# A change to a kernel

A Trainium2 kernel in raw Bass. Each change is traced through the code before it is run; then its result is given, and at the end why.

## The inputs

From the reference program:

~~~python
D_MODEL = 1024
BATCH = 1
SEQ = 256
DEPTH = 2
HEAD_DIM = 64
ROT_DIM = HEAD_DIM // 4
ROPE_THETA = 500000.0
EPS = 1e-6
NEG = -1e30
FORCE_SCORE = 1e9
Q_BLOCK = 128
DSA_HEADS = 8
DSA_WIDTH = DSA_HEADS * HEAD_DIM
DSA_KV_RANK = 128
IDX_HEADS = 4
IDX_DIM = 64
DSA_TOPK_MAX = 256
POOL_GROUPS = 4
POOL_WINDOWS = (2, 4, 8, 16)
POOL_WIDTH = 512
POOL_GDIM = POOL_WIDTH // POOL_GROUPS
NSA_HEADS = 8
NSA_KV_HEADS = 2
NSA_REP = NSA_HEADS // NSA_KV_HEADS
NSA_WIDTH = NSA_HEADS * HEAD_DIM
NSA_KV_COLS = 2 * NSA_KV_HEADS * HEAD_DIM
CMP_LEN = 32
CMP_STRIDE = 16
CMP_HIDDEN = 128
SEL_BLOCK = 64
SEL_N = 8
WINDOW = 256
D_FF = 2816
IN_SPLITS = (
    DSA_WIDTH,
    DSA_KV_RANK,
    IDX_HEADS * IDX_DIM,
    IDX_DIM,
    IDX_HEADS,
    POOL_WIDTH,
    NSA_WIDTH,
    NSA_KV_COLS,
    NSA_KV_COLS,
    NSA_KV_COLS,
    NSA_HEADS * 3,
    3 * D_MODEL,
)
N_IN = sum(IN_SPLITS)
kernel_name = "hybrid_dsa_pool_nsa_macaron"
_drawn_inputs = setup_inputs
def setup_inputs(seed: int = 0) -> dict:
    key = jax.random.key(seed)
    ks = jax.random.split(key, 32)
    def nrm(k, shape, scale):
        return jax.random.normal(k, shape, jnp.float32) * scale
    def gain(k, shape):
        return 1.0 + 0.05 * jax.random.normal(k, shape, jnp.float32)
    L, D, F = DEPTH, D_MODEL, D_FF
    start = jax.random.randint(ks[1], (BATCH, 1), 0, 1024)
    positions = (start + jnp.arange(SEQ, dtype=jnp.int32)[None, :]).astype(jnp.int32)
    return {
        "x": nrm(ks[0], (BATCH, SEQ, D), 1.0),
        "positions": positions,
        "ffn1_norm": gain(ks[2], (L, D)),
        "ffn1_gate": nrm(ks[3], (L, D, F), D ** -0.5),
        "ffn1_up": nrm(ks[4], (L, D, F), D ** -0.5),
        "ffn1_down": nrm(ks[5], (L, F, D), F ** -0.5),
        "mix_norm": gain(ks[6], (L, D)),
        "w_in": nrm(ks[7], (L, D, N_IN), D ** -0.5),
        "dsa_kv_norm": gain(ks[8], (L, DSA_KV_RANK)),
        "dsa_w_ukv": nrm(ks[9], (L, DSA_KV_RANK, 2 * HEAD_DIM), DSA_KV_RANK ** -0.5),
        "pool_w": nrm(ks[10], (L, POOL_GROUPS, POOL_GDIM, POOL_GDIM), POOL_GDIM ** -0.5),
        "pool_scale": gain(ks[11], (L, POOL_WIDTH)),
        "nsa_cmp_pos": nrm(ks[12], (L, 2, CMP_LEN, HEAD_DIM), 0.02),
        "nsa_cmp_w1": nrm(ks[13], (L, 2, CMP_LEN * HEAD_DIM, CMP_HIDDEN), (CMP_LEN * HEAD_DIM) ** -0.5),
        "nsa_cmp_w2": nrm(ks[14], (L, 2, CMP_HIDDEN, HEAD_DIM), CMP_HIDDEN ** -0.5),
        "proj_a": nrm(ks[15], (L, DSA_WIDTH, D), DSA_WIDTH ** -0.5),
        "proj_b": nrm(ks[16], (L, POOL_WIDTH, D), POOL_WIDTH ** -0.5),
        "proj_c": nrm(ks[17], (L, NSA_WIDTH, D), NSA_WIDTH ** -0.5),
        "w_out": nrm(ks[18], (L, D, D), D ** -0.5),
        "ffn2_norm": gain(ks[19], (L, D)),
        "ffn2_gate": nrm(ks[20], (L, D, F), D ** -0.5),
        "ffn2_up": nrm(ks[21], (L, D, F), D ** -0.5),
        "ffn2_down": nrm(ks[22], (L, F, D), F ** -0.5),
        "final_norm": gain(ks[23], (D,)),
    }
def setup_inputs(seed=0):
    import zlib
    import numpy as np
    out = dict(_drawn_inputs(seed))
    spreads = {}
    factors = {'dsa_kv_norm': 4.217, 'nsa_cmp_pos': 8.0}
    for name, (base, spread) in spreads.items():
        noise = np.random.default_rng([zlib.crc32(name.encode()), seed]).standard_normal(out[name].shape)
        drawn = base * np.exp(spread * noise) if base else spread * noise
        out[name] = __import__('jax').numpy.asarray(drawn.astype(out[name].dtype))
    for name, factor in factors.items():
        out[name] = (out[name] * factor).astype(out[name].dtype)
    return out
~~~

## The kernel

This version passes the check below. Parts that the changes do not touch are left out, as marked.

~~~python
import math
from contextlib import ExitStack
import numpy as np
import concourse.bass as bass
from concourse import mybir
F32 = mybir.dt.float32
F32R = mybir.dt.float32r
I32 = mybir.dt.int32
ALU = mybir.AluOpType
ACT = mybir.ActivationFunctionType
AX = mybir.AxisListType
P = 128
L, S, D, F = 2, 256, 1024, 2816
TOKS = S // P
KT = D // P
HD, HALF_ROT = 64, 8
EPS = 1e-6
NEG = -1e30
TAKEN = -3e38
THETA = 500000.0
TOPK = min(256, S // 4)
N_CMP = (S - 32) // 16 + 1
WINDOWS = (2, 4, 8, 16)
DMA_SCRATCH = 4096
ALLOCATED = DMA_SCRATCH + 4 * 32
ALIGN = 8192
UNIT = 2048
RING = 3
CREDIT = RING
PARTS = 2
PART = UNIT // PARTS
FCH = 256
FI = F // FCH
FFN_UNITS = 3 * FI
MIX_UNITS = 33
LAYER_UNITS = 2 * FFN_UNITS + MIX_UNITS
assert FFN_UNITS % RING == 0 and MIX_UNITS % RING == 0
PAD_UNITS = RING
C_CKV, C_IK, C_IW, C_GATE = 0, 128, 192, 196
C_S = 220
C_IQ, C_KVC, C_KVS, C_KVW, C_QN, C_QD, C_U = 220, 476, 732, 988, 1244, 1756, 2268
ZC = 2780
Z_CHUNKS = 6
CHUNKS = 12
W_G1, W_GM, W_G2, W_KVG, W_PSC, W_POS = 0, 8, 16, 24, 25, 29
W_UKV, W_POOL, W_W2 = 61, 189, 701
W_SMALL = 829
W1C = 2 * 16 * P
K_ID, K_FREQ = 0, 128
KC_FIRST = K_FREQ + HALF_ROT
K_CB, K_CMPB, K_VALID, K_BAND = (KC_FIRST + o for o in (0, 256, 288, 290))
BAND0 = P + max(WINDOWS)
BANDC = BAND0 + P
KC = K_BAND + len(WINDOWS) * BANDC
def _nsa(qt):
    return [("sel", qt, 0), ("sel", qt, 1), ("win", qt, 0), ("win", qt, 1), ("cmp", qt, 0)]
BATCHES = _nsa(0) + _nsa(1) + [("dsa", qt, g) for qt in range(2) for g in range(2)]
NB = len(BATCHES)
BANK_END = {("nsa", 0): 5, ("nsa", 1): 10, ("dsa", 0): 12, ("dsa", 1): 14}
LEAD = 2
WARM_UP = 16
def keys_of(b):
    kind, qt, _ = BATCHES[b]
    return N_CMP if kind == "cmp" else P * (qt + 1)
def heads_of(b):
    return 8 if BATCHES[b][0] == "cmp" else 4
def turns_of(b):
    kind, qt, _ = BATCHES[b]
    if kind == "cmp":
        return [[(h, 0) for h in range(grp, 8, 2)] for grp in range(2)]
    return [[(h, kb) for h in (0, 2, 1, 3)] for kb in range(qt + 1)]
def turn_names(b):
    return [f"p{b}_{j}" for j in range(len(turns_of(b)))]
def turn_order():
    names = ["ckv", "kv", "ik", "iq", "kd", "kvc", "ksw", "qn0", "qn1", "hid", "qd0", "qd1", "gelt", "cmpo"]
    extra = {0: ["band0"], 1: ["band1"], 2: ["yb0"], 3: ["yb1"]}
    for k in range(12):
        names += turn_names(k) + extra.get(k, [])
    names += turn_names(12) + turn_names(13) + ["mg0", "mg1", "mg2", "mg3"]
    return names
TURNS = turn_order()
TURN_AT = {n: i for i, n in enumerate(TURNS)}
PER_BANK = [len(TURNS[0::2]), len(TURNS[1::2])]
def trunk(nc, x_in, pos_in, stream, small_in, w1_in, const_in, final_in, out):
    ctx = ExitStack()
    with ctx:
        def sb(name, shape, dt=F32):
            return ctx.enter_context(nc.sbuf_tensor(name, shape, dt))
        def sem(name):
            return ctx.enter_context(nc.semaphore(name))
# ... lines 91 to 102 left out
        gates = sb("gates", [P, TOKS, 3 * D])
        gain = z[:, 0, 0:D]
# ... lines 105 to 127 left out
        sm = sb("sm", [P, 1024])
        probs = [sb("probs0", [P, 1024]), sb("probs1", [P, 1024])]
        pT = sb("pT", [P, 8, P])
        work = sb("work", [P, TOKS, S])
        top8 = sb("top8", [P, TOKS, 8])
        trig = sb("trig", [P, 2, TOKS, 16])
        cos16, sin16 = trig[:, 0], trig[:, 1]
        rot = sb("rot", [P, 2, TOKS, 8, 16])
        stat = sb("stat", [P, 64])
        ss, ms, msh, rs, t0, t1, rs_half, rs_sq = (stat[:, 2 * i : 2 * i + 2] for i in range(8))
        sskv, kms, kmsh, rkv, kt0, kt1 = (stat[:, 16 + 2 * i : 18 + 2 * i] for i in range(6))
        unread = stat[:, 28:29]
        posf = stat[:, 30:32]
        negmax = stat[:, 32:40]
        rowmax = stat[:, 40:48]
        sums = [stat[:, 48 + 8 * i : 56 + 8 * i] for i in range(2)]
        sig = sb("sig", [P, TOKS, 24])
        fac = sb("fac", [P, 8])
        windows = sm[:, :].rearrange("p (y k g n) -> p y k g n", y=2, k=16, g=2)
        ROWS = 2 * 16
        hid_v, hid_t, hid_odd = (oacc[0 : 2 * ROWS, P * i : P * (i + 1)] for i in range(3))
        gelT = oacc[:, 0 : 2 * ROWS].rearrange("p (y n) -> p y n", y=2)
        kcT = sb("kcT", [P, 16])
        vc = ikd[:, 0, :, :]
        posi = sb("posi", [P, TOKS], I32)
        ang = rot[:, 0, :, :, :].rearrange("p t h d -> p (t h d)")[:, 0 : 5 * 16].rearrange("p (s t f) -> p s t f", s=5, t=TOKS)
        def bank(name):
            return ctx.enter_context(nc.psum_tensor(name, [P, 512], F32))
        G = [bank("G0"), bank("G1")]
        T = [bank("T0"), bank("T1")]
        SC = [bank("SC0"), bank("SC1")]
        O = [bank("O0"), bank("O1")]
        ACC = [[SC[0], SC[1]], [O[0], O[1]]]
# ... lines 161 to 168 left out
        small_in_sem = sem("small_in_sem")
        w1_in_sem = sem("w1_in_sem")
        final_in_sem = sem("final_in_sem")
        x_up = sem("x_up")
# ... lines 173 to 175 left out
        squares_done = sem("squares_done")
# ... lines 177 to 195 left out
        negmax_done = sem("negmax_done")
        exp_done = sem("exp_done")
        weighed = sem("weighed")
        roped = sem("roped")
        kv_squares = sem("kv_squares")
        gate_tanh = sem("gate_tanh")
        shifted = sem("shifted")
        windows_done = sem("windows_done")
        gelu_inner = sem("gelu_inner")
        gelu_tanh = sem("gelu_tanh")
        gelu_done = sem("gelu_done")
        merged_done = sem("merged_done")
        out_ready = sem("out_ready")
        out_sent = sem("out_sent")
        dve_step = sem("dve_step")
        pool_step = sem("pool_step")
        block = ctx.enter_context(nc.Block())
        class Steps:
            def __init__(self, eng, s):
                self.eng, self.s, self.n = eng, s, 0
            def restart(self):
                self.eng.sem_clear(self.s)
                self.n = 0
            def then(self, ins, between=None):
                ins.then_inc(self.s, 1)
                self.n += 1
                if between:
                    between()
                self.eng.wait_ge(self.s, self.n)
        def filled(l, name):
            return l * len(TURNS) + TURN_AT[name] + 1
        def wait_drained(eng, l, *names, opening=None):
            last = [0, 0]
            for i in map(TURN_AT.get, names):
                last[i % 2] = max(last[i % 2], i // 2 + 1)
            if opening is not None:
                i = TURN_AT[opening]
                last[i % 2] = max(last[i % 2], i // 2)
            for b in range(2):
                if last[b]:
                    eng.wait_ge(t_drained[b], l * PER_BANK[b] + last[b])
        def turn_bank(name):
            return T[TURN_AT[name] % 2]
        def mark_drained(ins, name):
            ins.then_inc(t_drained[TURN_AT[name] % 2], 1)
        def ffn_base(l, occ):
            return l * LAYER_UNITS + occ * (FFN_UNITS + MIX_UNITS)
        def mix_base(l):
            return l * LAYER_UNITS + FFN_UNITS
        def unit_value(l, n):
            return l * LAYER_UNITS + n + 1 + CREDIT
        def part_value(n, part, base=0):
            return base * PARTS + (n * PARTS + part + 1 + CREDIT * PARTS)
        OPENING = [(0, 0), (1, 0), (0, 1), (1, 1)]
        def wait_g(eng, l, f):
            if f == 1 or f % 2 == 0 and f != 2:
                eng.wait_ge(g_filled, l * 20 + (f + 1) // 2 + 1)
            else:
                n = 0 if f == 2 else f - 1 if f < 24 else 23 + (f - 25) // 2 if f < 36 else 30 + (f - 37)
                eng.wait_ge(unit_used, unit_value(l, FFN_UNITS + n))
        BY_HALF = [(0, 0), (1, 0), (0, 1), (1, 1)]
        def lift_of(l, which):
            return l * 3 + which
        def after(l, occ):
            return (l + 1, 0) if occ else (l, 1)
        LIFT_GAIN = [W_G1, W_GM, W_G2]
        LIFT_LEAD = [3, 11, 3]
        LIFT_NEEDS = [[1, 2, 3, 4], [1, 2, 3, 4], [1, 3, 3, 4]]
        MERGED_ORDER = BY_HALF
        @block.sync
        def _(sp):
            def load_unit(j, n):
                sp.dma_start(raw[j][:, :], stream[n, :, :].rearrange("u p n -> p (u n)")).then_inc(raw_in[j], 16)
            x_v = x_in.rearrange("(t p) d -> p t d", p=P)
            sp.dma_start(x[:, 0, :], x_v[:, 0, :]).then_inc(x_in_sem[0], 16)
            sp.dma_start(const[:, 0:KC_FIRST], const_in[:, 0:KC_FIRST]).then_inc(first_const_in_sem, 16)
            load_unit(0, slice(0, 1))
            sp.dma_start(small[:, :], small_in[0, :, :]).then_inc(small_in_sem, 16)
            load_unit(1, slice(1, 2))
            sp.dma_start(x[:, 1, :], x_v[:, 1, :]).then_inc(x_in_sem[1], 16)
            load_unit(2, slice(2, 3))
            sp.dma_start(const[:, KC_FIRST:KC], const_in[:, KC_FIRST:KC]).then_inc(const_in_sem, 16)
            n_units = L * LAYER_UNITS + PAD_UNITS
            with sp.Fori(1, n_units // RING) as r:
                for j in range(RING):
                    sp.wait_ge(hi_done, r * RING * PARTS + (j + 1) * PARTS)
                    sp.wait_ge(lo_done, r * RING * PARTS + (j + 1) * PARTS)
                    load_unit(j, bass.ds(r * RING + j, 1))
            for j in range(1, RING):
                sp.wait_ge(raw_in[j], n_units // RING * 16)
            sp.wait_ge(x_up, 4 * (3 * L))
            sp.dma_start(gain, final_in.partition_broadcast(P)).then_inc(final_in_sem, 16)
            out_v = out.rearrange("(t p) d -> p t d", p=P)
            for tok in range(TOKS):
                for half in range(2):
                    sl = slice(half * 512, half * 512 + 512)
                    sp.wait_ge(out_ready, 2 * tok + half + 1)
                    sp.dma_start(out_v[:, tok, sl], x[:, tok, sl]).then_inc(out_sent, 16)
            sp.wait_ge(out_sent, 16 * 2 * TOKS)
        @block.gpsimd
        def _(pool):
            pool.dma_start(posi[:, :], pos_in).then_inc(pos_in_sem, 16)
            for tok in range(TOKS):
                pool.wait_ge(x_in_sem[tok], 16)
                pool.nop().then_inc(x_up, 2)
            steps = Steps(pool, pool_step)
            def series_term(n):
                return (-1.0) ** (n // 2) / float(math.factorial(n))
            def rope(cols, heads, last):
                v = cols.rearrange("p t (h d) -> p t h d", d=HD)
                c = cos16[:, :, :].unsqueeze(2).to_broadcast([P, TOKS, heads, 16])
                s = sin16[:, :, :].unsqueeze(2).to_broadcast([P, TOKS, heads, 16])
                a, b = rot[:, 0, :, 0:heads, :], rot[:, 1, :, 0:heads, :]
                pool.tensor_tensor(a, v[:, :, :, 0:16], c, ALU.mult)
                pool.tensor_tensor(b[:, :, :, 0:8], v[:, :, :, 8:16], s[:, :, :, 0:8], ALU.mult)
                steps.then(pool.tensor_tensor(b[:, :, :, 8:16], v[:, :, :, 0:8], s[:, :, :, 8:16], ALU.mult))
                o = pool.tensor_tensor(v[:, :, :, 0:16], a, b, ALU.add)
                if last:
                    o.then_inc(roped, 1)
                else:
                    steps.then(o)
# ... lines 317 to 352 left out
            for l in range(L):
# ... lines 354 to 376 left out
                for gg in range(4):
                    y_, g = gg // 2, gg % 2
                    for ko in range(2):
                        k = slice(8 * ko, 8 * ko + 8)
                        tokens = kvcT[:, gg, 16 * ko : 16 * ko + 16 * N_CMP].rearrange(
                            "p (n k two) -> p k n two", k=8, two=2)[:, :, :, 0]
                        posn = small[:, W_POS + 16 * y_ + 8 * ko : W_POS + 16 * y_ + 8 * ko + 8]
                        ins = pool.tensor_tensor(
                            windows[:, y_, k, g, 0:N_CMP], tokens, posn.unsqueeze(2).to_broadcast([P, 8, N_CMP]), ALU.add)
                for y_ in range(2):
                    ins = pool.memset(windows[:, y_, :, :, N_CMP:16], 0.0)
                ins.then_inc(windows_done, 1)
                pool.wait_ge(gz_drained, l * 24 + 10)
                pool.wait_ge(roped, l * 8 + 7)
                rope(z[:, :, C_QD : C_QD + 512], 8, True)
                pool.wait_ge(roped, l * 8 + 8)
        @block.scalar
        def _(act):
            def round_unit(s):
                for c in range(0, UNIT, PART):
                    act.activation(whi[s][:, c : c + PART], raw[s][:, c : c + PART], ACT.Copy).then_inc(hi_done, 1)
            def split(l, at, u):
                n = at + u
                s = n % RING
                act.wait_ge(raw_in[s], (l * (LAYER_UNITS // RING) + n // RING + 1) * 16)
                act.wait_ge(unit_used, l * LAYER_UNITS + (n + 1))
                round_unit(s)
            def split_in_loop(l, i, at, u):
                n = at + u
                s = n % RING
                act.wait_ge(raw_in[s], (l * (LAYER_UNITS // RING) + i + n // RING + 1) * 16)
                act.wait_ge(unit_used, l * LAYER_UNITS + i * RING + (n + 1))
                round_unit(s)
            def lift(l, which, tok):
                v = lift_of(l, which)
                if which == 0 and tok == 0:
                    act.wait_ge(small_in_sem, (l + 1) * 16)
                for half in range(2):
                    act.wait_ge(xt_filled, v * 4 + 2 * tok + half + 1)
                    for k in range(4):
                        g = LIFT_GAIN[which] + half * 4 + k
                        act.activation(
                            xhi[:, half * 4 + k, tok * P : (tok + 1) * P], T[half][:, k * P : (k + 1) * P],
                            ACT.Copy, scale=small[:, g : g + 1],
                        ).then_inc(xhi_done, 1)
            def square(v, tok):
                if tok:
                    act.wait_ge(x_up, (v + 1) * 4)
                    act.wait_ge(squares_done, v * 2 + 1)
                act.activation(
                    probs[0][:, :], x[:, tok, :], ACT.Square, accum_out=ss[:, tok : tok + 1]
                ).then_inc(squares_done, 1)
            def ffn(l, occ):
                o = l * 2 + occ
                at = occ * (FFN_UNITS + MIX_UNITS)
# ... lines 432 to 438 left out
                def swish(g, tok, last_unit):
                    if tok:
                        act.wait_ge(unit_used, last_unit + 1 + CREDIT)
                    else:
                        act.wait_ge(gu_filled, g + 1)
                    act.activation(tg[:, tok, :], G[tok][:, 0:FCH], ACT.Tanh, scale=rs_half[:, tok : tok + 1]).then_inc(
                        tanh_done, 1
                    )
                def round_h(n, j, turned):
                    act.wait_ge(ht_filled, n)
                    act.activation(hThi[j].rearrange("p k t -> p (k t)"), turned, ACT.Copy).then_inc(ht_hi_done, 1)
                by_dve = hT.rearrange("p k t -> p (k t)")
                act.wait_ge(rstd_done, lift_of(l, 2 * occ) + 1)
                if occ == 0:
                    act.wait_ge(merged_done, l * 4 + 1)
# ... lines 454 to 457 left out
                else:
                    act.wait_ge(xlo_done, (lift_of(l, 2) + 1) * 16)
                    act.dma_start(
                        small[:, :], small_in[bass.ds(l + 1, 1), :, :].rearrange("l p n -> p (l n)")
                    ).then_inc(small_in_sem, 16)
                swish(o * FI, 0, None)
                split(l, at, 3)
# ... lines 465 to 489 left out
            def mixer(l):
                at = FFN_UNITS
                act.wait_ge(rstd_done, lift_of(l, 1) + 1)
                def drain_z(f):
                    c, tok = OPENING[f] if f < 4 else (f // 2, f % 2)
                    wait_g(act, l, f)
                    lo, hi = (0, C_S) if c == 0 else (C_S + (c - 1) * 512, C_S + c * 512)
                    act.activation(
                        z[:, tok, lo:hi], G[f % 2][:, 0 : hi - lo], ACT.Copy, scale=rs[:, tok : tok + 1]
                    ).then_inc(gz_drained, 1)
                def drain_gate(c, tok):
                    wait_g(act, l, 2 * c + tok)
                    o = (c - Z_CHUNKS) * 512
                    act.activation(
                        gates[:, tok, o : o + 512], G[tok][:, :], ACT.Tanh, scale=rs_half[:, tok : tok + 1]
                    ).then_inc(gz_drained, 1)
                def drain(name, dst, src, **kw):
                    act.wait_ge(t_filled, filled(l, name))
                    mark_drained(act.activation(dst, src, kw.pop("func", ACT.Copy), **kw), name)
                def relu(qt):
                    n = P * (qt + 1)
                    act.wait_ge(s_filled, l * (NB + 2) + qt + 1)
                    if qt:
                        act.wait_ge(index_summed, l * 2 + 1)
                    rl = sm[:, 0 : 4 * n].rearrange("p (a b n) -> p a b n", a=2, b=2)
                    for half in range(2):
                        ins = act.activation(
                            rl[:, :, half, :], SC[half][:, 0 : 2 * n].rearrange("p (a n) -> p a n", a=2),
                            ACT.Relu, scale=1.0 / 16,
                        )
                    ins.then_inc(s_drained, 1)
                def exps(b):
                    n, nh = keys_of(b), heads_of(b)
                    w = 16 if n == N_CMP else n
                    act.wait_ge(negmax_done, l * NB + b + 1)
                    if b >= 2:
                        act.wait_ge(t_filled, filled(l, turn_names(b - 2)[-1]))
                    for hh in range(nh):
                        ins = act.activation(
                            probs[b % 2][:, hh * w : hh * w + n], sm[:, hh * w : hh * w + n], ACT.Exp,
                            scale=0.125, bias=negmax[:, hh : hh + 1], accum_out=sums[b % 2][:, hh : hh + 1],
                        )
                    ins.then_inc(exp_done, 1)
                def drain_probs(b):
                    if b:
                        act.wait_ge(values_done, l * NB + b)
                    rows = N_CMP if BATCHES[b][0] == "cmp" else P
                    for j, name in enumerate(turn_names(b)):
                        n = len(turns_of(b)[j])
                        drain(
                            name, pT[0:rows, 4 * j : 4 * j + n, :].rearrange("p b q -> p (b q)"),
                            turn_bank(name)[0:rows, 0 : n * P],
                        )
                def split_y(name, dst, ks):
                    tok = MERGED_ORDER[int(name[-1])][0]
                    act.wait_ge(t_filled, filled(l, name))
                    act.activation(
                        dst[:, ks : ks + 4, tok * P : (tok + 1) * P],
                        turn_bank(name)[:, :].rearrange("p (k t) -> p k t", k=4), ACT.Copy,
                    ).then_inc(t_hi_done, 1)
                def split_mg(j):
                    split_y(f"mg{j}", xhi, 4 * MERGED_ORDER[j][1])
                def split_o(branch, tok, dst, ks):
                    act.wait_ge(values_done, l * NB + BANK_END[branch, tok])
                    act.activation(
                        dst[:, ks : ks + 4, tok * P : (tok + 1) * P],
                        O[tok][:, :].rearrange("p (k t) -> p k t", k=4), ACT.Copy,
                    ).then_inc(t_hi_done, 1)
# ... lines 558 to 560 left out
                for tok in range(TOKS):
# ... lines 562 to 565 left out
                    ).then_inc(kv_squares, 1)
                act.activation(sig[:, :, :], z[:, :, C_GATE : C_GATE + 24], ACT.Tanh, scale=0.5).then_inc(gate_tanh, 1)
                split(l, at, 3)
                split(l, at, 4)
# ... lines 570 to 600 left out
                act.wait_ge(gelu_inner, l + 1)
                act.activation(hid_t, hid_t, ACT.Tanh, scale=0.7978845608028654).then_inc(gelu_tanh, 1)
                split(l, at, 11)
                drain_z(10)
# ... lines 605 to 665 left out
                split(l, at, 34)
                square(lift_of(l, 2), 0)
                square(lift_of(l, 2), 1)
                lift(l, 2, 1)
                split(l, at, 35)
            act.nop().then_inc(hi_done, CREDIT * PARTS)
            act.wait_ge(raw_in[0], 16)
            act.wait_ge(unit_used, 1)
            round_unit(0)
            for l in range(L):
                ffn(l, 0)
                mixer(l)
                ffn(l, 1)
            for tok in range(TOKS):
                act.wait_ge(x_up, 12 * L + 2 * tok + 2)
                square(3 * L, tok)
            act.wait_ge(small_in_sem, (L + 1) * 16)
        @block.vector
        def _(dve):
            steps = Steps(dve, dve_step)
            def split(l, at, u):
                n = at + u
                for part in range(PARTS):
                    dve.wait_ge(hi_done, part_value(n, part, l * LAYER_UNITS))
                    subtract_hi(n % RING, part)
            def split_in_loop(l, i, at, u):
                n = at + u
                for part in range(PARTS):
                    dve.wait_ge(hi_done, part_value(n, part, l * LAYER_UNITS + i * RING))
                    subtract_hi(n % RING, part)
            def subtract_hi(s, part):
                c = slice(part * PART, (part + 1) * PART)
                dve.tensor_tensor(
                    wlo[s][:, c], raw[s][:, c], whi[s][:, c].bitcast(F32), ALU.subtract
                ).then_inc(lo_done, 1)
            def rsqrt(sumsq, m, mh, r, a, b, n, between=None):
                def then(ins):
                    steps.then(ins, between)
                then(dve.tensor_scalar(m, sumsq, 1.0 / n, EPS, ALU.mult, ALU.add))
                dve.tensor_scalar(r.bitcast(I32), m.bitcast(I32), -0.5, float(0x5F3759DF), ALU.mult, ALU.add)
                then(dve.tensor_scalar(mh, m, -0.5, None, ALU.mult))
                for _ in range(3):
                    then(dve.tensor_tensor(a, r, r, ALU.mult))
                    then(dve.tensor_tensor(b, a, mh, ALU.mult))
                    then(dve.scalar_tensor_tensor(r, b, 1.5, r, ALU.add, ALU.mult))
            def lift_tile(l, which, tok, kt):
                if kt % 4 == 0:
                    dve.wait_ge(xhi_done, lift_of(l, which) * 16 + tok * 8 + kt + 4)
                sl = slice(tok * P, (tok + 1) * P)
                g = LIFT_GAIN[which] + kt
                dve.scalar_tensor_tensor(
                    xlo[:, kt, sl], T[kt // 4][:, kt % 4 * P : (kt % 4 + 1) * P], small[:, g : g + 1],
                    xhi[:, kt, sl].bitcast(F32), ALU.mult, ALU.subtract,
                ).then_inc(xlo_done, 1)
            def lift_first(l, which):
                if which == 0:
                    dve.wait_ge(small_in_sem, (l + 1) * 16)
                for kt in range(KT):
                    lift_tile(l, which, 0, kt)
            def lift_second(l, which):
                steps.restart()
                dve.wait_ge(squares_done, lift_of(l, which) * 2 + 2)
                order = iter([None] * LIFT_LEAD[which] + list(range(KT)))
                def between():
                    kt = next(order, None)
                    if kt is not None:
                        lift_tile(l, which, 1, kt)
                rsqrt(ss, ms, msh, rs, t0, t1, D, between)
                dve.tensor_scalar(rs_half, rs, 0.5, None, ALU.mult)
                dve.tensor_tensor(rs_sq, rs, rs, ALU.mult).then_inc(rstd_done, 1)
                for kt in order:
                    if kt is not None:
                        lift_tile(l, which, 1, kt)
            def ffn(l, occ):
# ... lines 740 to 746 left out
                def swiglu(g, tok, chain):
                    dve.wait_ge(tanh_done, g * 2 + tok + 1)
                    chain(dve.scalar_tensor_tensor(h[:, tok, :], tg[:, tok, :], 1.0, G[tok][:, 0:FCH], ALU.add, ALU.mult))
                    dve.scalar_tensor_tensor(
                        h[:, tok, :], h[:, tok, :], rs_sq[:, tok : tok + 1], G[tok][:, FCH : 2 * FCH], ALU.mult, ALU.mult
                    ).then_inc(h_done, 1)
                def turn_h(g):
                    dve.wait_ge(h_done, g * 2 + 2)
                    blocks = h.rearrange("p t (k c j) -> p t k c j", k=2, c=4)
                    turned = hT.rearrange("p k (t r i) -> p t k r i", t=TOKS, r=4)
                    for r in range(4):
                        for c in range(4):
                            ins = dve.transpose(
                                turned[32 * c : 32 * c + 32, :, :, r, :], blocks[32 * r : 32 * r + 32, :, :, c, :])
                    ins.then_inc(ht_filled, 1)
                def rest_of_h(n, j, turned):
                    dve.wait_ge(ht_hi_done, n)
                    dve.tensor_tensor(
                        hTlo[j].rearrange("p k t -> p (k t)"), turned,
                        hThi[j].rearrange("p k t -> p (k t)").bitcast(F32), ALU.subtract,
                    ).then_inc(ht_lo_done, 1)
                by_dve = hT.rearrange("p k t -> p (k t)")
                def x_update(tok):
                    if tok:
                        dve.wait_ge(unit_used, unit_value(l, at + FFN_UNITS - 1))
                    else:
                        dve.wait_ge(acc_done, o + 1)
                    for half in range(2):
                        sl = slice(half * 512, half * 512 + 512)
                        dve.scalar_tensor_tensor(
                            x[:, tok, sl], ACC[tok][half][:, :], 0.25, x[:, tok, sl], ALU.mult, ALU.add
                        ).then_inc(x_up, 1)
                steps.restart()
                dve.wait_ge(rstd_done, lift_of(l, 2 * occ) + 1)
                swiglu(o * FI, 0, steps.then)
                split(l, at, 3)
# ... lines 783 to 797 left out
                last = FI - 1
                steps.restart()
                dve.wait_ge(ht_filled, o * FI + last)
                swiglu(o * FI + last, 0, steps.then)
                split(l, at, 3 * last + 2)
                swiglu(o * FI + last, 1, steps.then)
                split(l, at, 3 * last + 3)
                rest_of_h(o * FI + FI, 1, T[0][:, :])
                if (l, occ) != (L - 1, 1):
                    m, which = after(l, occ)
                    split(l, at, FFN_UNITS + 1)
                    x_update(0)
                    lift_first(m, which)
                    x_update(1)
                    split(l, at, FFN_UNITS + 2)
                    lift_second(m, which)
                else:
                    x_update(0)
                    x_update(1)
            def mixer(l):
                at = FFN_UNITS
                then = steps.then
                def index_scores(qt):
                    n = P * (qt + 1)
                    dve.wait_ge(s_drained, l * (NB + 2) + qt + 1)
                    w = work[:, qt, 0:n]
                    for hh in range(4):
                        r = sm[:, hh * n : (hh + 1) * n]
                        iw = z[:, qt, C_IW + hh : C_IW + hh + 1]
                        if hh == 0:
                            then(dve.tensor_scalar(w, r, iw, None, ALU.mult))
                        else:
                            ins = dve.scalar_tensor_tensor(w, r, iw, w, ALU.mult, ALU.add)
                            if hh == 3:
                                ins.then_inc(index_summed, 1)
                                dve.wait_ge(index_summed, l * 2 + qt + 1)
                            else:
                                then(ins)
                    then(dve.tensor_tensor(w, w, const[:, K_CB + S - n : K_CB + S], ALU.add))
                def topk_round():
                    for qt in range(2):
                        ins = dve.max(top8[:, qt, :], work[:, qt, 0 : P * (qt + 1)])
                    then(ins)
                    for qt in range(2):
                        w = work[:, qt, 0 : P * (qt + 1)]
                        ins = dve.match_replace(w, top8[:, qt, :], w, TAKEN)
                    then(ins)
                def selection_bias():
                    for qt in range(2):
                        w = work[:, qt, 0 : P * (qt + 1)]
                        ins = dve.tensor_scalar(w, w, 0.5 * TAKEN, NEG, ALU.is_ge, ALU.mult)
                    then(ins)
                    for qt in range(2):
                        n = P * (qt + 1)
                        w = work[:, qt, 0:n]
                        ins = dve.tensor_tensor(w, w, const[:, K_CB + S - n : K_CB + S], ALU.min)
                    then(ins)
# ... lines 855 to 893 left out
                def split_o(n_hi, tok, dst_hi, dst_lo, ks):
                    dve.wait_ge(t_hi_done, l * 10 + n_hi)
                    sl = slice(tok * P, (tok + 1) * P)
                    dve.tensor_tensor(
                        dst_lo[:, ks : ks + 4, sl], O[tok][:, :].rearrange("p (k t) -> p k t", k=4),
                        dst_hi[:, ks : ks + 4, sl].bitcast(F32), ALU.subtract).then_inc(o_drained, 1)
                def split_y(name, n_hi, dst_hi, dst_lo, ks):
                    tok = MERGED_ORDER[int(name[-1])][0]
                    dve.wait_ge(t_hi_done, l * 10 + n_hi)
                    sl = slice(tok * P, (tok + 1) * P)
                    mark_drained(dve.tensor_tensor(
                        dst_lo[:, ks : ks + 4, sl], turn_bank(name)[:, :].rearrange("p (k t) -> p k t", k=4),
                        dst_hi[:, ks : ks + 4, sl].bitcast(F32), ALU.subtract), name)
                def gated(b_, branch, half, tok):
# ... lines 908 to 912 left out
                    total = gates[:, tok, D + half * 512 : D + half * 512 + 512]
                    dve.scalar_tensor_tensor(own, own, 1.0, G[tok][:, :], ALU.add, ALU.mult).then_inc(gp_drained, 1)
                    dve.wait_ge(gp_drained, l * 12 + f - 24 + 1)
                    if b_:
# ... lines 917 to 950 left out
                dve.wait_ge(gelu_tanh, l + 1)
                dve.scalar_tensor_tensor(hid_t, hid_t, 1.0, hid_v, ALU.add, ALU.mult).then_inc(gelu_done, 1)
                mask_and_max(0)
                split(l, at, 12)
# ... lines 955 to 998 left out
                def split_mg(j):
                    split_y(f"mg{j}", 7 + j, xhi, xlo, 4 * MERGED_ORDER[j][1])
# ... lines 1001 to 1009 left out
                split_mg(3)
                def x_update(half, tok):
                    sl = slice(half * 512, half * 512 + 512)
                    wait_g(dve, l, 36 + 2 * half + tok)
                    dve.scalar_tensor_tensor(
                        x[:, tok, sl], G[tok][:, :], 0.5, x[:, tok, sl], ALU.mult, ALU.add
                    ).then_inc(x_up, 1)
                x_update(0, 0)
                split(l, at, 32)
                x_update(0, 1)
                split(l, at, 33)
                x_update(1, 0)
                lift_first(l, 2)
                split(l, at, 34)
                x_update(1, 1)
                lift_second(l, 2)
                split(l, at, 35)
            dve.nop().then_inc(lo_done, CREDIT * PARTS)
            dve.nop().then_inc(merged_done, 1)
            for part in range(PARTS):
                dve.wait_ge(hi_done, part_value(0, part))
                subtract_hi(0, part)
            for l in range(L):
                steps.restart()
                ffn(l, 0)
                mixer(l)
                ffn(l, 1)
            dve.wait_ge(squares_done, 6 * L + 2)
            rsqrt(ss, ms, msh, rs, t0, t1, D)
            dve.wait_ge(final_in_sem, 16)
            for tok in range(TOKS):
                for half in range(2):
                    sl = slice(half * 512, half * 512 + 512)
                    dve.scalar_tensor_tensor(
                        x[:, tok, sl], x[:, tok, sl], rs[:, tok : tok + 1], gain[:, sl], ALU.mult, ALU.mult
                    ).then_inc(out_ready, 1)
        @block.tensor
        def _(pe):
            def mm3(o, ahi, alo, bhi, blo, first, last):
                pe.matmul(o, ahi, bhi, start=first, stop=False)
                pe.matmul(o, ahi, blo, start=False, stop=False)
                return pe.matmul(o, alo, bhi, start=False, stop=last)
            def wait_part(l, n, part):
                pe.wait_ge(lo_done, part_value(n, part, l * LAYER_UNITS))
            def lift(l, which, tok, half):
                v, j = lift_of(l, which), 2 * tok + half
                pe.wait_ge(x_up, v * 4 + LIFT_NEEDS[which][j])
                if tok:
                    pe.wait_ge(xlo_done, v * 16 + 4 * (j - 1))
                for k in range(4):
                    c = half * 512 + k * P
                    ins = pe.transpose(T[half][:, k * P : (k + 1) * P], x[:, tok, c : c + P], ident)
                ins.then_inc(xt_filled, 1)
            def wait_lifted(l, which, tok, kt):
                pe.wait_ge(xlo_done, lift_of(l, which) * 16 + tok * 8 + kt + 1)
            def gemm_half(o, tok, hi, lo, k0, s, n, first, last, unit=None, before=None):
                for k in range(4):
                    if unit and k % 2 == 0:
                        unit(k // 2)
                    if before:
                        before(k0 + k)
                    sl = slice(tok * P, (tok + 1) * P)
                    ins = mm3(
                        o[:, 0:n], hi[:, k0 + k, sl], lo[:, k0 + k, sl], whi[s][:, k * n : (k + 1) * n],
                        wlo[s][:, k * n : (k + 1) * n], first and k == 0, last and k == 3,
                    )
                return ins
            def ffn(l, occ):
# ... lines 1078 to 1083 left out
                def gate_up(i, tok, peeled=False):
# ... lines 1085 to 1088 left out
                    for a in range(2):
# ... lines 1090 to 1092 left out
                        def unit(part):
                            pe.wait_ge(lo_done, part_value(slot + a, part, base))
                        def lifted(kt):
                            wait_lifted(l, which, tok, kt)
                        ins = gemm_half(
                            G[tok], tok, xhi, xlo, 4 * a, (slot + a) % RING, 512, a == 0, a == 1,
                            unit=None if tok else unit, before=lifted if peeled else None)
                        if tok and a == 0:
                            ins.then_inc(unit_used, 1)
                    ins.then_inc(unit_used if tok else gu_filled, 1)
                def turn_h(n):
                    pe.wait_ge(h_done, n * 2)
                    for k in range(2):
                        for tok in range(TOKS):
                            ins = pe.transpose(
                                T[0][:, k * S + tok * P : k * S + (tok + 1) * P], h[:, tok, k * P : (k + 1) * P], ident)
                    ins.then_inc(ht_filled, 1)
                def down(n, base, u, first=False, between=None, turn=None):
                    s, j = u % RING, 1 if between else 0
                    pe.wait_ge(ht_lo_done, n)
                    for tok in range(TOKS):
                        sl = slice(tok * P, (tok + 1) * P)
                        for half in range(2):
                            if between:
                                between(tok, half)
                            if turn is not None and tok and half == 0:
                                turn_h(turn)
                            for k in range(2):
                                if tok == 0 and half == 0:
                                    pe.wait_ge(lo_done, part_value(u, k, base))
                                c = k * D + half * 512
                                ins = mm3(
                                    ACC[tok][half][:, :], hThi[j][:, k, sl], hTlo[j][:, k, sl], whi[s][:, c : c + 512],
                                    wlo[s][:, c : c + 512], first and k == 0, between is not None and k == 1,
                                )
                        if tok:
                            ins.then_inc(unit_used, 1)
                        elif between:
                            ins.then_inc(acc_done, 1)
                def lift_between(tok, half):
                    if (l, occ) != (L - 1, 1) and tok and half:
                        m, nxt = after(l, occ)
                        lift(m, nxt, 0, 0)
                        lift(m, nxt, 0, 1)
                gate_up(0, 0, peeled=True)
                gate_up(0, 1, peeled=True)
                gate_up(1, 0)
                gate_up(1, 1)
# ... lines 1141 to 1150 left out
            def mixer(l):
# ... lines 1152 to 1174 left out
                def unit_gemm(g, u, hi, lo, k0, tok, first, last):
                    def unit(part):
                        wait_part(l, at + u, part)
                    return gemm_half(
                        G[g], tok, hi, lo, k0, (at + u) % RING, 512, first, last, unit=None if tok else unit)
                def open_turn(name, *needs):
                    wait_drained(pe, l, *needs, opening=name)
                    return turn_bank(name)
                def turn(name, tiles, rows=P):
                    t = open_turn(name)
                    for n, src in enumerate(tiles):
                        ins = pe.transpose(t[0:rows, n * P : (n + 1) * P], src, ident)
                    ins.then_inc(t_filled, 1)
                def scores(si, qT, kT_, pairs, qt, n):
                    if si:
                        pe.wait_ge(s_drained, l * (NB + 2) + si)
                    for j, pr in enumerate(pairs):
                        for half in range(2):
                            rows = slice(half * HD, (half + 1) * HD)
                            ins = pe.matmul(
                                SC[half][:, j * n : (j + 1) * n], qT[rows, pr, qt * P : (qt + 1) * P], kT_[rows, 0:n],
                                start=True, stop=True)
                    ins.then_inc(s_filled, 1)
                def batch_scores(b):
                    kind, qt, g = BATCHES[b]
                    if b == 0:
                        wait_drained(pe, l, "qn0", "qn1", "ksw")
                    if kind == "cmp" and qt == 0:
                        wait_drained(pe, l, "cmpo")
                    if kind == "dsa" and qt == 0 and g == 0:
                        wait_drained(pe, l, "qd0", "qd1", "kd")
                    qT = qdT if kind == "dsa" else qnT
                    keys = {"sel": kswT[:, 0, :], "win": kswT[:, 1, :], "cmp": kcT, "dsa": kdT}[kind]
                    pairs = range(4) if kind == "cmp" else range(2 * g, 2 * g + 2)
                    scores(b + 2, qT, keys, pairs, qt, keys_of(b))
                def batch_turn(b):
                    n = keys_of(b)
                    w = 16 if n == N_CMP else n
                    bw = min(n, P)
                    pe.wait_ge(weighed, l * NB + b + 1)
                    for j, name in enumerate(turn_names(b)):
                        turn(
                            name,
                            [probs[b % 2][:, hh * w + kb * P : hh * w + kb * P + bw] for hh, kb in turns_of(b)[j]],
                            rows=bw)
# ... lines 1220 to 1244 left out
                def wait_roped(n):
                    pe.wait_ge(roped, l * 8 + n)
                def pairs_of(col, n):
                    return [z[:, tok, col + P * pr : col + P * (pr + 1)] for pr in n for tok in range(TOKS)]
# ... lines 1249 to 1343 left out
                def project(b_, half, hi, lo, k0, toks=range(TOKS)):
                    for tok in toks:
                        f = 24 + 4 * b_ + 2 * half + tok
                        if f < 26:
                            pe.wait_ge(gz_drained, l * 24 + f - 1)
                        else:
                            pe.wait_ge(gp_drained, l * 12 + f - 25)
                        ins = unit_gemm(tok, 23 + 2 * b_ + half, hi, lo, k0, tok, True, True)
                        ins.then_inc(unit_used if tok else g_filled, 1)
# ... lines 1353 to 1364 left out
                def turn_mg(j):
                    tok, half = MERGED_ORDER[j]
                    pe.wait_ge(merged_done, l * 4 + j + 2)
                    turn(f"mg{j}", [gates[:, tok, D + half * 512 + k * P : D + half * 512 + (k + 1) * P] for k in range(4)])
# ... lines 1369 to 1373 left out
                for n in range(2):
                    for tok in range(TOKS):
# ... lines 1376 to 1378 left out
                        else:
                            pe.wait_ge(x_up, lift_of(l, 2) * 4 + f - 37)
                        for a in range(2):
                            u = 29 + 2 * n + a
# ... lines 1383 to 1399 left out
IN_SPLITS = (512, 128, 256, 64, 4, 512, 512, 256, 256, 256, 24, 3072)
PAIRED = [0, 4, 1, 5, 2, 6, 3, 7]
def _tiles(w):
    k, n = w.shape
    return w.reshape(k // P, P, n).transpose(1, 0, 2).reshape(P, -1)
def _ffn_units(gate, up, down):
    units = []
    def gu(i):
        c = slice(i * FCH, (i + 1) * FCH)
        w = np.concatenate([gate[:, c], up[:, c]], axis=1)
        units.extend([_tiles(w[:512]), _tiles(w[512:])])
    def dn(i):
        units.append(_tiles(down[i * FCH : (i + 1) * FCH]))
# ... lines 1413 to 1458 left out
def kernel(x, positions, ffn1_norm, ffn1_gate, ffn1_up, ffn1_down, mix_norm, w_in,
# ... lines 1460 to 1495 left out
    for name, v in arrays.items():
        arrays[name] = v = np.ascontiguousarray(v)
        args.append(nc.dram_tensor(name, v.shape, mybir.dt.from_np(v.dtype), kind="ExternalInput").ap())
    args.append(nc.dram_tensor("out", (S, D), F32, kind="ExternalOutput").ap())
# ... lines 1500 to 1503 left out
~~~

## The check

Each version is built for the chip and then run in the instruction-level simulator with its race detector on. The run must end, and the outputs must be finite and agree with the reference within bounds. A version can fail by a data race, a semaphore race, a deadlock, NaN or inf, wrong values, a read of memory that it has not written, or a refusal by the build. The simulator fills memory that was never written with NaN and refuses most reads of bytes that still belong to an earlier tile.

## Change 1, to the kernel above

~~~diff
--- before.py
+++ after.py
@@ -138,6 +138,8 @@
         sskv, kms, kmsh, rkv, kt0, kt1 = (stat[:, 16 + 2 * i : 18 + 2 * i] for i in range(6))
         unread = stat[:, 28:29]
         posf = stat[:, 30:32]
+        ss_rest, ms_part = kt0, kt1
+        scaled = gates[:, :, 0:D]
         negmax = stat[:, 32:40]
         rowmax = stat[:, 40:48]
         sums = [stat[:, 48 + 8 * i : 56 + 8 * i] for i in range(2)]
@@ -205,7 +207,10 @@
         gelu_tanh = sem("gelu_tanh")
         gelu_done = sem("gelu_done")
         merged_done = sem("merged_done")
-        out_ready = sem("out_ready")
+        last_half_done = sem("last_half_done")
+        gained = [sem(f"gained{i}") for i in range(TOKS)]
+        last_rstd_done = sem("last_rstd_done")
+        out_ready = [sem(f"out_ready{i}") for i in range(TOKS)]
         out_sent = sem("out_sent")
         dve_step = sem("dve_step")
         pool_step = sem("pool_step")
@@ -286,11 +291,10 @@
             sp.wait_ge(x_up, 4 * (3 * L))
             sp.dma_start(gain, final_in.partition_broadcast(P)).then_inc(final_in_sem, 16)
             out_v = out.rearrange("(t p) d -> p t d", p=P)
-            for tok in range(TOKS):
-                for half in range(2):
-                    sl = slice(half * 512, half * 512 + 512)
-                    sp.wait_ge(out_ready, 2 * tok + half + 1)
-                    sp.dma_start(out_v[:, tok, sl], x[:, tok, sl]).then_inc(out_sent, 16)
+            for tok, half in ((1, 0), (0, 0), (1, 1), (0, 1)):
+                sl = slice(half * 512, half * 512 + 512)
+                sp.wait_ge(out_ready[tok], half + 1)
+                sp.dma_start(out_v[:, tok, sl], scaled[:, tok, sl]).then_inc(out_sent, 16)
             sp.wait_ge(out_sent, 16 * 2 * TOKS)
         @block.gpsimd
         def _(pool):
@@ -390,6 +394,11 @@
                 pool.wait_ge(roped, l * 8 + 7)
                 rope(z[:, :, C_QD : C_QD + 512], 8, True)
                 pool.wait_ge(roped, l * 8 + 8)
+            pool.wait_ge(final_in_sem, 16)
+            for half in range(2):
+                sl = slice(half * 512, half * 512 + 512)
+                pool.wait_ge(x_up, 12 * L + half + 1)
+                pool.tensor_tensor(scaled[:, 0, sl], x[:, 0, sl], gain[:, sl], ALU.mult).then_inc(gained[0], 1)
         @block.scalar
         def _(act):
             def round_unit(s):
@@ -676,10 +685,21 @@
                 ffn(l, 0)
                 mixer(l)
                 ffn(l, 1)
+            act.wait_ge(small_in_sem, (L + 1) * 16)
             for tok in range(TOKS):
-                act.wait_ge(x_up, 12 * L + 2 * tok + 2)
-                square(3 * L, tok)
-            act.wait_ge(small_in_sem, (L + 1) * 16)
+                for half in range(2):
+                    sums_to = (ss, ss_rest)[half][:, tok : tok + 1]
+                    act.wait_ge(x_up, 12 * L + 2 * tok + half + 1)
+                    if tok or half:
+                        act.wait_ge(squares_done, 6 * L + 2 * tok + half)
+                    act.activation(
+                        probs[0][:, 0:512], x[:, tok, half * 512 : half * 512 + 512], ACT.Square, accum_out=sums_to
+                    ).then_inc(squares_done, 1)
+            act.wait_ge(last_rstd_done, 1)
+            for half in range(2):
+                sl = slice(half * 512, half * 512 + 512)
+                act.wait_ge(gained[0], half + 1)
+                act.activation(scaled[:, 0, sl], scaled[:, 0, sl], ACT.Copy, scale=rs[:, 0:1]).then_inc(out_ready[0], 1)
         @block.vector
         def _(dve):
             steps = Steps(dve, dve_step)
@@ -811,9 +831,6 @@
                     x_update(1)
                     split(l, at, FFN_UNITS + 2)
                     lift_second(m, which)
-                else:
-                    x_update(0)
-                    x_update(1)
             def mixer(l):
                 at = FFN_UNITS
                 then = steps.then
@@ -1034,15 +1051,39 @@
                 ffn(l, 0)
                 mixer(l)
                 ffn(l, 1)
-            dve.wait_ge(squares_done, 6 * L + 2)
-            rsqrt(ss, ms, msh, rs, t0, t1, D)
-            dve.wait_ge(final_in_sem, 16)
+            steps.restart()
             for tok in range(TOKS):
                 for half in range(2):
                     sl = slice(half * 512, half * 512 + 512)
+                    dve.wait_ge(last_half_done, 2 * tok + half + 1)
                     dve.scalar_tensor_tensor(
-                        x[:, tok, sl], x[:, tok, sl], rs[:, tok : tok + 1], gain[:, sl], ALU.mult, ALU.mult
-                    ).then_inc(out_ready, 1)
+                        x[:, tok, sl], ACC[tok][half][:, :], 0.25, x[:, tok, sl], ALU.mult, ALU.add
+                    ).then_inc(x_up, 1)
+                    if tok:
+                        if half == 0:
+                            dve.wait_ge(final_in_sem, 16)
+                        dve.wait_ge(x_up, 12 * L + 2 * tok + half + 1)
+                        dve.tensor_tensor(scaled[:, tok, sl], x[:, tok, sl], gain[:, sl], ALU.mult).then_inc(gained[tok], 1)
+            dve.wait_ge(squares_done, 6 * L + 3)
+            steps.then(dve.tensor_scalar(ms_part, ss, 1.0 / D, EPS, ALU.mult, ALU.add))
+            dve.wait_ge(squares_done, 6 * L + 4)
+            steps.then(dve.scalar_tensor_tensor(ms, ss_rest, 1.0 / D, ms_part, ALU.mult, ALU.add))
+            dve.tensor_scalar(rs.bitcast(I32), ms.bitcast(I32), -0.5, float(0x5F3759DF), ALU.mult, ALU.add)
+            steps.then(dve.tensor_scalar(msh, ms, -0.5, None, ALU.mult))
+            for n in range(3):
+                for tok in range(TOKS):
+                    r, b = rs[:, tok : tok + 1], t1[:, tok : tok + 1]
+                    ins = dve.scalar_tensor_tensor(b, r, msh[:, tok : tok + 1], r, ALU.mult, ALU.mult)
+                steps.then(ins)
+                ins = dve.scalar_tensor_tensor(rs, t1, 1.5, rs, ALU.add, ALU.mult)
+                if n < 2:
+                    steps.then(ins)
+            ins.then_inc(last_rstd_done, 1)
+            dve.wait_ge(last_rstd_done, 1)
+            dve.wait_ge(gained[1], 2)
+            for half in range(2):
+                sl = slice(half * 512, half * 512 + 512)
+                dve.tensor_scalar(scaled[:, 1, sl], scaled[:, 1, sl], rs[:, 1:2], None, ALU.mult).then_inc(out_ready[1], 1)
         @block.tensor
         def _(pe):
             def mm3(o, ahi, alo, bhi, blo, first, last):
@@ -1109,6 +1150,7 @@
                     ins.then_inc(ht_filled, 1)
                 def down(n, base, u, first=False, between=None, turn=None):
                     s, j = u % RING, 1 if between else 0
+                    very_last = between is not None and (l, occ) == (L - 1, 1)
                     pe.wait_ge(ht_lo_done, n)
                     for tok in range(TOKS):
                         sl = slice(tok * P, (tok + 1) * P)
@@ -1125,6 +1167,10 @@
                                     ACC[tok][half][:, :], hThi[j][:, k, sl], hTlo[j][:, k, sl], whi[s][:, c : c + 512],
                                     wlo[s][:, c : c + 512], first and k == 0, between is not None and k == 1,
                                 )
+                            if very_last:
+                                ins.then_inc(last_half_done, 1)
+                        if very_last:
+                            continue
                         if tok:
                             ins.then_inc(unit_used, 1)
                         elif between:
~~~

### Trace

1. The hunks, in order.
 - Views: `ss_rest, ms_part = kt0, kt1` (stat columns 24:26 and 26:28) and `scaled = gates[:, :, 0:D]`.
 - Semaphores: `last_half_done`, `gained[2]`, `last_rstd_done` and `out_ready[2]` are created, five more than before.
 - SP stores `scaled` in the order (1,0), (0,0), (1,1), (0,1).
 - Pool writes `scaled[:, 0]` as x times gain.
 - ACT squares 512-column halves, then scales `scaled[:, 0]` by rs.
 - DVE loses the last layer's `x_update` calls. Its tail now updates x by half, writes `scaled[:, 1]` and computes rs.
 - PE increments `last_half_done` per half in the very last `down`, and skips `unit_used` and `acc_done` there.

2. PE. `very_last` needs `between` set and (l, occ) = (1, 1). `between` also supplies the stop flag, so it marks the final down unit. The increment stands inside the half loop, on the `ins` from k = 1: (0,0) gives 1, (0,1) gives 2, (1,0) gives 3, (1,1) gives 4. DVE waits for `2 * tok + half + 1`, the same 1 to 4. The Trainium skill's TensorE page says MATMULs start and complete in program order, so each value means that bank's group is finished.

3. Does reading a half early collide in PSUM? DVE reads SC[0] while PE writes SC[1], then O[0], O[1]. `ACC = [[SC[0], SC[1]], [O[0], O[1]]]` gives four separate banks, and no later matmul returns to a finished one. No shared bank arises.

4. Who needed the skipped `unit_used`? FFN_UNITS = 33 and LAYER_UNITS = 99, so the last unit is 197.
 - Rounding unit n waits for `unit_used` n+1 with credit 3, that is, for units through n-3. DVE's last split is `3 * last + 3` = 33, unit 99+66+33 = 198; its ACT partner would wait for 199, meaning units 0..195.
 - The splits of FFN_UNITS+1 and +2 on DVE are only in the branch that is not last.
 - The waiter on unit 197, `x_update(1)`, is removed, and so is `x_update(0)` with `acc_done`.
 - Part of ffn is left out; the printed lines show no other waiter.

5. Could SP stall before loading gain? n_units = 201, so r runs 1..66. At r = 66, j = 2 the waits are `hi_done` and `lo_done` ≥ 402 = 6 + 2·198, units 0..197. DVE subtracts 197 and 198 before its tail. SP then waits for `raw_in` 67·16 and `x_up` 24, reached after the last mixer (4 initial, 20 from five sublayers). DVE's later wait for `final_in_sem` therefore depends on nothing behind it.

6. `x_up` runs 25, 26, 27, 28 in the tail.
 - Pool waits for 25 and 26 and reads x[:, 0] half by half.
 - ACT waits for 25, 26, 27, 28.
 - DVE, for tok 1, waits for 27 and 28 before rereading the x half it has just written, which closes its own read-after-write.
 - x is not overwritten after that, unlike the old in-place scaling.

7. Squares. Six lifts leave `squares_done` at 12.
 - The four new activations make 13..16. The waits before the second to fourth are 13, 14 and 15, so the rewrites of `probs[0][:, 0:512]` are serial.
 - The first rewrite follows `x_up` 25, which follows DVE's `lift_second` wait for both earlier squares.
 - DVE reads `ss` at 15: halves (0,0), (0,1), (1,0) are done, so both `ss` columns are present. It reads `ss_rest` at 16, after (0,1) and (1,1).
 - Is kt0 still in use? It sits at stat[:, 24:26], clear of `unread` at 28. Its printed name belongs to the kv norm, whose DVE work precedes the tail in the chain leading to `x_up` 25.

8. The rsqrt chain.
 - `ms_part` = ss/D + EPS, then ms = ss_rest/D + ms_part; EPS enters once.
 - The initial rs write is followed by the msh write carrying the step and its wait, so both precede the first Newton read. DVE is strict FIFO per the TensorE page's queue note.
 - Each round computes t1 = (r·msh)·r per token with a [P,1] scalar, waits on the second token's instruction, then rs = (t1 + 1.5)·rs. With msh = -0.5m this equals the old a, b, r sequence.
 - Rounds 0 and 1 step; round 2 increments `last_rstd_done`, which DVE itself waits for.
 - Each instruction receives one increment.

9. `steps.restart()` clears `dve_step` in the tail. Is an increment outstanding? The last user is `swiglu(..., 1, steps.then)`, whose step waits for itself before the split. Only DVE waits on it. The new waits count from zero: no unordered clear.

10. Is `gates[:, :, 0:D]` free when Pool writes it?
 - Its users in the printed lines are ACT's tanh drain and DVE's `gated`, where `own` is updated and `gp_drained` waited; the merged total is at D onward.
 - PE's `turn_mg` reads the D part after `merged_done`, and the w_out product feeds DVE's mixer `x_update`. Pool's `x_up` 25 therefore comes after all of them; DVE's writes of token 1 come later still.
 - Lines 105 to 127 are left out, so an ffn buffer overlaid on gates cannot be excluded; the printed `gates` is its own `sb` allocation.

11. Who writes `scaled` before each read?
 - Token 0: Pool after `final_in_sem` 16; ACT after `gained[0]` 1 and 2, and after `last_rstd_done` for rs; SP after `out_ready[0]` 1 and 2.
 - Token 1: DVE, `gained[1]` 2 waited by DVE itself, then scaling in place, and `out_ready[1]` 1 and 2.
 - Each semaphore has one incrementing engine. SP's four waits match, and `out_sent` ends at 64.
 - SP's store order blocks no producer, since no engine waits for a store.

12. Operand legality. Pool reads x and z and writes gates, all SBUF fp32; it has no PSUM operand. DVE takes one PSUM tensor in the x update. ACT Copy with a [P,1] scale and DVE `tensor_scalar` with a [P,1] scalar are allowed by the ScalarE and VectorE pages. All start at partition 0. No tensor grows, and five extra semaphores are few against the 256 on the core, of which some are reserved.

13. ACT's `small_in_sem` wait moved ahead of the squares: 16 initially plus two loads gives 48 = (L+1)·16, issued at the starts of both second ffns. It depends on nothing in the tail.

14. No fault follows from the printed lines. The riskiest access is Pool's write into `gates[:, 0, 0:D]` while PE is still finishing token 1; `pool.wait_ge(x_up, 12 * L + half + 1)` closes it against the mixer. Dropping `unit_used` is the next risk, and the count of 199 for unit 198 shows it is not needed. The forecast is a pass, with the hidden buffer definitions as the remaining doubt.

Verdict before the run: it passes the check (chance of passing: 88 in 100).

### Result

The version passed the check. It also gave the right result on a Trainium2 chip.

## Why change 1 passed

A near version failed with a data race:

~~~text
RaceCondition: Single-core race (core 0)
READ(gates) without proper synchronization with prior op WRITE(gates) which is Pool instruction #153, but this READ is only synchronized with Pool instructions through #152.
Prior Instruction I-377 :  PL TensorTensor wait:S[x_up]>=25 out=[dt.float32@gates_set:[[6144, 128], [1, 512]]] in=[dt.float32@x_set:[[2048, 128], [1, 512]], dt.float32@z_set:[[5560, 128], [1, 512]]] op=AluOpType.mult  update:S[gained]++1
[cut]
~~~

From that version to this one:

~~~diff
--- before.py
+++ after.py
@@ -209,5 +209,5 @@
         merged_done = sem("merged_done")
         last_half_done = sem("last_half_done")
-        gained = sem("gained")
+        gained = [sem(f"gained{i}") for i in range(TOKS)]
         last_rstd_done = sem("last_rstd_done")
         out_ready = [sem(f"out_ready{i}") for i in range(TOKS)]
@@ -399,5 +399,5 @@
                 sl = slice(half * 512, half * 512 + 512)
                 pool.wait_ge(x_up, 12 * L + half + 1)
-                pool.tensor_tensor(scaled[:, 0, sl], x[:, 0, sl], gain[:, sl], ALU.mult).then_inc(gained, 1)
+                pool.tensor_tensor(scaled[:, 0, sl], x[:, 0, sl], gain[:, sl], ALU.mult).then_inc(gained[0], 1)
         @block.scalar
         def _(act):
@@ -699,5 +699,5 @@
             for half in range(2):
                 sl = slice(half * 512, half * 512 + 512)
-                act.wait_ge(gained, half + 1)
+                act.wait_ge(gained[0], half + 1)
                 act.activation(scaled[:, 0, sl], scaled[:, 0, sl], ACT.Copy, scale=rs[:, 0:1]).then_inc(out_ready[0], 1)
         @block.vector
@@ -1064,5 +1064,5 @@
                             dve.wait_ge(final_in_sem, 16)
                         dve.wait_ge(x_up, 12 * L + 2 * tok + half + 1)
-                        dve.tensor_tensor(scaled[:, tok, sl], x[:, tok, sl], gain[:, sl], ALU.mult).then_inc(gained, 1)
+                        dve.tensor_tensor(scaled[:, tok, sl], x[:, tok, sl], gain[:, sl], ALU.mult).then_inc(gained[tok], 1)
             dve.wait_ge(squares_done, 6 * L + 3)
             steps.then(dve.tensor_scalar(ms_part, ss, 1.0 / D, EPS, ALU.mult, ALU.add))
@@ -1081,5 +1081,5 @@
             ins.then_inc(last_rstd_done, 1)
             dve.wait_ge(last_rstd_done, 1)
-            dve.wait_ge(gained, 4)
+            dve.wait_ge(gained[1], 2)
             for half in range(2):
                 sl = slice(half * 512, half * 512 + 512)
~~~

The place most easily broken is the token-0 product in `scaled`. Pool writes it and ACT reads it, while DVE makes the same kind of product for token 1.

In the near version both engines incremented one `gained`. ACT's `act.wait_ge(gained, half + 1)` asked for 1 and 2, which DVE's two token-1 increments could supply while Pool was still writing.

The message shows this. Pool #153 (I-377, `wait:S[x_up]>=25`, `update:S[gained]++1`, 512 columns of `gates`) is the token-0 first-half multiply, and the READ is synchronized only through #152. The printed part of the message does not name the reader; it is likely ACT's `activation` on `scaled[:, 0, sl]`.

The deciding rule comes from the code and the message: a count on a shared semaphore that the other engine's increments can reach does not say which engine raised it.

Here Pool alone raises `gained[0]` (to 1 and 2) and ACT waits on it. DVE alone raises `gained[1]` and waits for 2. The old `dve.wait_ge(gained, 4)` needed all four increments, so no other engine's count could stand in for DVE's own. `out_ready` is likewise split between ACT and DVE. The near version on a chip: not run; the passing version's chip run gave the right result.

The trace in hindsight. The forecast was right. Step 11 decided it, with ACT behind `gained[0]` and "Each semaphore has one incrementing engine". Step 14 instead ranked the reuse of `gates` as riskiest; the near run shows the shared count was a real danger.

Too wide in step 1: "DVE loses the last layer's `x_update` calls". Only that layer's second ffn loses them; its first ffn and its mixer keep theirs.

False in step 8: "Each instruction receives one increment". The rs seed and the three first-token t1 writes, four instructions, receive none; a later instruction's step covers them.

False in step 11: "no engine waits for a store". SP waits for `out_sent` 64, though no producer does.

Step 10 and the waiter list of step 4 rested partly on left-out lines. The result settles, for these runs, the doubts over a buffer overlaid on `gates` and the dropped `unit_used`.

To carry over. When a change splits one job between two engines, check for each wait that its count cannot be reached by the other engine's increments, and give each producer its own semaphore where it can.
